# A change to a kernel

A Trainium2 kernel in raw Bass. Each change is traced through the code before it is run; then its result is given, and at the end why.

## The inputs

From the reference program:

~~~python
D_MODEL = 1024
BATCH = 1
SEQ = 512
DEPTH = 2
N_MIXERS = 2
PLE_DIM = 256
CONV_DIM = D_MODEL
CONV_WIDTH = 31
HEAD_DIM = 64
HEADS_PER_GROUP = 8
DILATION_GROUPS = ((128, 1), (512, 4), (2048, 16))
N_GROUPS = len(DILATION_GROUPS)
QKV_DIM = N_GROUPS * HEADS_PER_GROUP * HEAD_DIM
ATTN_OUT_DIM = HEADS_PER_GROUP * HEAD_DIM
BLOCK = 128
ROPE_THETA = 500000.0
ROT_DIM = HEAD_DIM // 4
EPS = 1e-6
NEG_INF = -1e30
N_CONV_LAYERS = (DEPTH + 1) // 2
N_ATTN_LAYERS = DEPTH // 2
OUT_SCALE = (2.0 * DEPTH) ** -0.5
PLE_SCALE = 0.5
DEPTH_2 = 1
CHUNK = 64
ATT_HEADS = 8
ATT_KV_HEADS = 2
ATT_HEAD_DIM = 64
IDX_HEADS = 8
IDX_HEAD_DIM = 64
TOPK_MAX = 256
Q_BLOCK = 128
MLSTM_HEADS = 4
MLSTM_QK_DIM = 64
MLSTM_V_DIM = 128
CONV_WIDTH_2 = 4
MIX_A = ATT_HEADS * ATT_HEAD_DIM
MIX_B = MLSTM_HEADS * MLSTM_V_DIM
D_FF = 2816
D_IN = sum(SPLIT_WIDTHS)
_drawn_inputs = setup_inputs
def setup_inputs(seed=0):
    out = dict(first_inputs(seed))
    for name, value in second_inputs(seed + 1).items():
        if name != "x":
            out[name + "_2"] = value
    return out
def setup_inputs(seed=0):
    import zlib
    import numpy as np
    out = dict(_drawn_inputs(seed))
    spreads = {}
    factors = {'norm_g': 7.191,
     'conv_dw_b': 5.406,
     'conv_ln_g': 8.0,
     'conv_ln_b': 8.0,
     'attn_q_norm': 8.0,
     'attn_k_norm': 8.0,
     'ple_norm_g': 33.731,
     'ffn1_norm_2': 5.276,
     'mix_norm_2': 3.849,
     'q_norm_2': 94.389,
     'k_norm_2': 92.637,
     'idx_k_norm_2': 112.232,
     'conv_b_2': 28.871,
     'b_i_2': 200.0,
     'b_f_2': 39.472,
     'm_head_norm_2': 64.0,
     'ffn2_norm_2': 23.702}
    for name, (base, spread) in spreads.items():
        noise = np.random.default_rng([zlib.crc32(name.encode()), seed]).standard_normal(out[name].shape)
        drawn = base * np.exp(spread * noise) if base else spread * noise
        out[name] = __import__('jax').numpy.asarray(drawn.astype(out[name].dtype))
    for name, factor in factors.items():
        out[name] = (out[name] * factor).astype(out[name].dtype)
    return out
~~~

## The kernel

This version passes the check below. Parts that the changes do not touch are left out, as marked.

~~~python
from collections import defaultdict
from contextlib import ExitStack, contextmanager
import numpy as np
import concourse.bass as bass
from concourse import mybir
P = 128
S = 512
D = 1024
KC = D // P
RING = 4
AHEAD = 3
EPS = 1e-6
NEG = -1e30
TAKEN = -3e38
CONV_W = 31
D_FF = 2816
FF = D_FF // P
HEAD = 64
# ... lines 19 to 38 left out
LINE = 128
PARAM_ROW = -(-NPARAM // LINE) * LINE
# ... lines 41 to 51 stand in the diff
ROUND = 1.5 * 2.0 ** 23
# ... lines 53 to 64 left out
    def at(self, sem, off=0):
        v = self.n.get(sem, 0) + off
        if self.i is not None and self.rate.get(sem, 0):
            if v <= 0 and not isinstance(sem, str):
                raise ValueError(f"a wait in a loop against {v}: {sem.name}")
            return self.i * self.rate[sem] + v
        return v
    def up(self, sem, by=1):
        self.n[sem] = self.n.get(sem, 0) + by
        return self.at(sem)
    @contextmanager
    def repeat(self, eng, times, rates):
        before = dict(self.n)
        self.rate = rates
        with eng.Fori(0, times) as i:
            self.i = i
            yield i
        self.i = None
        made = {s: v - before.get(s, 0) for s, v in self.n.items() if v != before.get(s, 0)}
        if made != {s: r for s, r in rates.items() if r}:
            raise ValueError("rates: " + str({(s if isinstance(s, str) else s.name): r for s, r in made.items()}))
        for s, r in made.items():
            self.n[s] = before.get(s, 0) + r * times
# ... lines 88 to 98 left out
MIX_TILES = (("v", 3), ("kv", 0), ("q", 0), ("o", 0), ("q", 1), ("q", 2), ("o", 1), ("q", 3), ("kv", 2), ("o", 2),
# ... lines 100 to 108 left out
SPARSE_UNITS = [(c, half, b) for b in range(NQ) for c in range(4) for half in range(2)]
# ... lines 110 to 115 left out
def build(nc, weights, x_in, ple_in, pos_in, params_in, consts_in, masks_in, out, spill):
    ctx = ExitStack()
    with ctx:
        def sb(name, shape, dt=F32):
            return ctx.enter_context(nc.sbuf_tensor(name, shape, dt))
        def sem(name):
            return ctx.enter_context(nc.semaphore(name))
        sb("edge", [P, LINE - LINE // 4])
        X = sb("X", [P, KC, S])
        def scope(*specs):
            with ExitStack() as s:
                return [s.enter_context(nc.sbuf_tensor(n, sh, dt)) for n, sh, dt in specs]
        H_hi, H_lo = scope(("H_hi", [P, KC, S], F32R), ("H_lo", [P, KC, S], F32R))
# ... lines 129 to 132 left out
        w_raw = sb("w_raw", [P, RING, D])
        w_hi = sb("w_hi", [P, RING, D], F32R)
        w_lo = sb("w_lo", [P, RING, D])
        par = sb("par", [P, PARAM_ROW])
        con = sb("con", [P, NCONST])
        sq = sb("sq", [P, 2, S])
        tmp = sb("tmp", [P, 2, S])
        var = sb("var", [P, S])
        r0 = sb("r0", [P, S])
        rs = sb("rs", [P, S])
        rx = sb("rx", [P, S])
        ps = ctx.enter_context(nc.psum_tensor("ps", [P, 8, S], F32))
        def const(name, n=P):
            return con[:, CONSTS[name]:CONSTS[name] + n]
        def col(name, j=0, n=1):
            return par[:, PARAMS[name] + j:PARAMS[name] + j + n]
# ... lines 149 to 151 left out
        with ExitStack() as s_first:
# ... lines 153 to 163 left out
            _, _, _, rp = scope(("rp_Y", [P, KC, S], F32), ("rp_G", [P, KC, S], F32), ("rp_raw", [P, 4, S], F32),
                                ("rp", [P, 5, S], F32))
            (at_raw, at_pair, at_mask, at_T, at_SG, at_Sm, at_PT, at_Yh, at_Yl, at_V, at_st) = scope(
                ("at_raw", [P, 12, S], F32), ("at_pair", [P, 2, S], F32), ("at_mask", [P, 4, S], F32),
# ... lines 168 to 174 stand in the diff
                return s_mix.enter_context(nc.sbuf_tensor(n, sh, dt))
            N_hi, N_lo = keep("N_hi", [P, KC, S], F32R), keep("N_lo", [P, KC, S], F32R)
            IW = keep("IW", [P, NQ, LINE // 4], F32)
# ... lines 178 to 180 left out
            with ExitStack() as s_ml:
                ml_U, ml_k, ml_m, ml_h, ml_EB, ml_cT = [s_ml.enter_context(nc.sbuf_tensor(n, sh, F32)) for n, sh in (
# ... lines 183 to 189 left out
        landed = [sem(f"landed{i}") for i in range(RING)]
# ... lines 191 to 195 left out
        hi_done = sem("hi_done")
        lo_landed = [sem(f"lo_landed{i}") for i in range(RING)]
        tile_done = sem("tile_done")
        read_out = sem("read_out")
        ended = {e: sem(f"ended_{e}") for e in ("act", "dve", "pe", "pool")}
        act_chain = sem("act_chain")
        dve_chain = sem("dve_chain")
        gated = sem("gated")
# ... lines 204 to 216 left out
        scaled = sem("scaled")
# ... lines 218 to 231 left out
        tmp_done = sem("tmp_done")
        split_hi = sem("split_hi")
        split_lo = sem("split_lo")
# ... lines 235 to 263 left out
        decay_done = sem("decay_done")
# ... lines 265 to 270 stand in the diff
        def begin(k, stage):
            k.n[tile_done], k.n[read_out] = TILES0[stage], READ0[stage]
        def stage_end(eng, own, k, stage):
            for s, v in k.n.items():
                if stage == 9 and s in (s_done, m_done, e_done, p_done):
                    continue
                if v and s not in (tile_done, read_out, "prep", "tile") and s not in landed + lo_landed:
                    if followed.setdefault((stage, s), v) != v:
                        raise ValueError(f"stage {stage}, {own}: {s.name} {v}, others {followed[stage, s]}")
            if stage not in BARRIERS:
                return
            eng.drain().then_inc(ended[own], 1)
            k.up(ended[own])
            for other in ended:
                if other != own:
                    eng.wait_ge(ended[other], k.up(ended[other]))
# ... lines 287 to 317 left out
        def gate_a(n, width=None):
            t, n = (X, 4 + n) if n < 4 else (ga_late, n - 4)
            return t[:, n, :] if width is None else t[:, n:n + width, :]
        def first_out(t):
            if t == 0:
                return ml_sm[:, :]
            if t < IDX_TILE:
                return ml_U[:, t - 1, :]
            if t == IDX_TILE:
                return ds_kvi[:, 1, :]
            return ds_U[:, t - 2, :] if t < 10 else ml_U[:, t - 6, :]
# ... lines 329 to 335 left out
        def attention_over(k, chunk=(), unit=(), pair=()):
            for kind, sems in (("chunk", chunk), ("unit", unit), ("pair", pair)):
                for s in sems:
                    k.n[s] = k.n.get(s, 0) + TIMES[kind]
        def bank_of(tile):
            return (tile + 3) % 4
# ... lines 342 to 345 left out
        def chunk(t, j):
# ... lines 347 to 352 stand in the diff
            at = 256 * low + 32 * c + CONV_W - 1 - t
# ... lines 354 to 357 left out
        def _(sp):
            for q in (2, 3):
                sp.dma_start(X[:, 2 * q:2 * q + 2, :], x_in[:, 2 * q:2 * q + 2, :]).then_inc(x_loaded[q], 16)
            for u in range(RING):
                sp.dma_start(w_raw[:, u, :], weights[u]).then_inc(landed[u], 16)
            sp.wait_ge(lo_landed[1], 16)
            for q in range(2):
# ... lines 365 to 379 stand in the diff
        def _(pool):
# ... lines 381 to 387 stand in the diff
                pool.wait_ge(y_hi, c + 1)
                pool.dma_start(cv_yl[:, c % 2, PAD:PAD + S], cv_a[:, c % 2, :], accum_op=ALU.add).then_inc(y_lo, 16)
            def channel_sum(c):
# ... lines 391 to 393 left out
                else:
                    pool.wait_ge(sum_landed, 16 * c)
                    pool.dma_start(at_C[:, :], cv_Y[:, c, :], accum_op=ALU.add).then_inc(sum_landed, 16)
# ... lines 397 to 429 left out
        def _(act):
            k = Counts()
            k.up(x_summed)
            def link(instr):
                instr.then_inc(act_chain, 1)
                act.wait_ge(act_chain, k.up(act_chain))
            def copy(out_ap, in_ap):
                return act.activation(out_ap, in_ap, ACT.Copy)
# ... lines 438 to 442 left out
                    act.wait_ge(tile_done, k.at("prep", 1 - RING))
# ... lines 444 to 448 left out
            def prep():
                prep_hi()
                prep_low()
            def prep_rates(tiles, **more):
                return {"prep": tiles, **{landed[s]: 4 * tiles for s in range(RING)}}
# ... lines 454 to 493 left out
            def split(dst, src_slot=None, src=None):
                act.wait_ge(tmp_done, k.up(tmp_done))
                copy(dst, tmp[:, src_slot, :] if src is None else src).then_inc(split_hi, 1)
                k.up(split_hi)
# ... lines 498 to 514 left out
            def adds_to_x(parts, hi, gain, squared=True, between=None, keep=False, ahead=0):
                for u in range(KC):
                    for _ in range(parts if u < KC - ahead else 0):
                        prep()
                    if between is not None:
                        between(u)
                    if squared:
# ... lines 522 to 540 stand in the diff
            begin(k, 0)
            logs()
            act.wait_ge(x_loaded[2], 16)
            act.activation(sq[:, :, :], X[:, 4:6, :], ACT.Square).then_inc(first_squared, 1)
            act.wait_ge(x_loaded[3], 16)
            for j in range(2):
                act.activation(tmp[:, j, :], X[:, 6 + j, :], ACT.Square).then_inc(first_squared, 1)
# ... lines 548 to 749 left out
            begin(k, 6)
# ... lines 751 to 761 stand in the diff
            logs()
            guess(4, 1.0 / D)
# ... lines 764 to 926 left out
            for m in range(4):
                prep()
                act.wait_ge(tmp_done, k.up(tmp_done))
                copy(m_hi[:, 2 * m:2 * m + 2, :], mb[:, 2 * m:2 * m + 2, :]).then_inc(split_hi, 1)
                k.up(split_hi)
                if m == 1:
                    act.dma_start(X[:, 4:8, :], spill[:, 4:8, :]).then_inc(x_back, 16)
            stage_end(act, "act", k, 11)
            begin(k, 12)
# ... lines 936 to 945 stand in the diff
            k = Counts()
            k.up(x_summed)
            def link(instr):
                instr.then_inc(dve_chain, 1)
                dve.wait_ge(dve_chain, k.up(dve_chain))
            def prep():
                k.up("prep")
            def prep_rates(tiles):
                return {"prep": tiles}
# ... lines 955 to 994 left out
            def add_x(m, n, src, scale, made):
                dve.scalar_tensor_tensor(X[:, m:m + n, :], src, scale, X[:, m:m + n, :], ALU.mult, ALU.add)\
                    .then_inc(made, 1)
                dve.wait_ge(made, k.up(made))
            def split(dst, src, hi):
                dve.wait_ge(split_hi, k.up(split_hi))
                dve.tensor_tensor(dst, src, hi.bitcast(F32), ALU.subtract).then_inc(split_lo, 1)
                k.up(split_lo)
# ... lines 1003 to 1023 left out
                    dve.tensor_tensor(tmp[:, v, :], ps[:, bank_of(k.n["prep"] - AHEAD - 1), :], rx[:, :], ALU.mult)\
# ... lines 1025 to 1033 left out
            def adds_to_x(parts, scale, hi, lo, gain, squared=True, between=None, moved=()):
                if squared:
                    link(dve.memset(var[:, :], 0.0))
                def aside(u):
                    for _ in range(parts):
                        prep()
                    if u and squared:
                        split_x(u - 1, 1, hi, lo, gain)
# ... lines 1042 to 1078 stand in the diff
            begin(k, 0)
# ... lines 1080 to 1292 left out
            dve.wait_ge(restored, 16)
# ... lines 1294 to 1303 stand in the diff
                dve.wait_ge(tile_done, TILES0[9] + t + 1)
                dve.tensor_tensor(first_out(t), ps[:, bank_of(TILES0[9] + t), :], rx[:, :], ALU.mult)\
# ... lines 1306 to 1348 left out
            def normalise(u):
                n = P * (SPARSE_UNITS[u][2] + 1)
                dve.wait_ge(e_done, k.up(e_done))
                link(dve.reciprocal(ds_st[:, u, 3:4], ds_st[:, u, 2:3]))
                dve.tensor_scalar(ds_P[:, u % 2, 0:n], ds_P[:, u % 2, 0:n], ds_st[:, u, 3:4], None, ALU.mult)\
                    .then_inc(p_done, 1)
                k.up(p_done)
# ... lines 1356 to 1497 left out
            for m in range(4):
# ... lines 1499 to 1504 left out
                dve.tensor_tensor(y, y, g, ALU.add).then_inc(tmp_done, 1)
                dve.wait_ge(tmp_done, k.up(tmp_done))
                split(m_lo[:, 2 * m:2 * m + 2, :], y, m_hi[:, 2 * m:2 * m + 2, :])
                dve.wait_ge(split_lo, k.at(split_lo))
            stage_end(dve, "dve", k, 11)
            begin(k, 12)
            dve.wait_ge(x_back, 32)
# ... lines 1512 to 1521 stand in the diff
            k = Counts()
            k.up(x_summed)
            def tile(groups, arriving=None, room=None, between=None):
                s = k.n.get("tile", 0) % RING
                k.up("tile")
                pe.wait_ge(lo_landed[s], k.up(lo_landed[s], 16))
                for bank, first, last, blocks in groups:
                    if room is not None and bank in room:
                        pe.wait_ge(read_out, room[bank])
                    for n, (b, x_hi, x_lo) in enumerate(blocks):
# ... lines 1532 to 1536 left out
                        wl = w_lo[:, s, b * P:(b + 1) * P].bitcast(F32R)
                        for q, (w, x) in enumerate(((wh, x_hi), (wh, x_lo), (wl, x_hi))):
                            mm = pe.matmul(ps[:, bank, :], w, x, start=first and n == 0 and q == 0,
                                           stop=last and n == len(blocks) - 1 and q == 2,
                                           skip_group_check=between is not None)
# ... lines 1542 to 1585 left out
            def arrivals(per=1):
                return [k.n[split_lo] - KC // per + 1 + n // per for n in range(KC)]
            def blocks(hi, lo, n=KC, at=0, first=0):
                return [(first + b, hi[:, at + b, :], lo[:, at + b, :]) for b in range(n)]
# ... lines 1590 to 1593 left out
            def pair(hi, lo, arriving=None):
                pe.wait_ge(read_out, k.at(read_out, -1))
                for n in range(2):
                    tile([(bank_of(k.n["tile"]), True, True, blocks(hi, lo))], None if n else arriving)
                k.up(read_out)
# ... lines 1599 to 1609 left out
            def squared(n=KC):
                k.up(x_squared, n)
                k.up(x_summed, n)
            def ple(hi, lo, late, filling, least=(0,) * KC):
                pe.wait_ge(read_out, max(least[1], k.at(read_out, -2)))
                two_tiles([bank_of(k.n["tile"] + n) for n in range(2)], hi, lo, arrivals(), held_back(late, filling), norm)
                k.up(read_out, 2)
                for u in range(2, KC):
# ... lines 1618 to 1643 stand in the diff
                for _ in range(times):
# ... lines 1645 to 1879 left out
            for n in range(4):
                mm = first_projection(n, (3,))
# ... lines 1882 to 1892 left out
            k.up(split_lo, KC)
            stage_end(pe, "pe", k, 5)
            begin(k, 6)
# ... lines 1896 to 1905 stand in the diff
            begin(k, 9)
            def turn_values(h, bank):
# ... lines 1908 to 1910 left out
                for b in range(NQ):
                    mm = pe.transpose(ps[:, bank, b * P:(b + 1) * P], ml_U[:, 4 + h, b * P:(b + 1) * P], ident)
                mm.then_inc(v_turned, 1)
            def index_pairs(b):
                def pair(n):
# ... lines 1916 to 2091 left out
            pe.wait_ge(read_out, max(READ0[12] - 1, k.at(read_out, -2)))
            two_tiles([bank_of(k.n["tile"] + n) for n in range(2)], m_hi, m_lo, arrivals(2), held_back(2, 4))
            k.up(read_out, 2)
            for u in range(2, KC):
                single(m_hi, m_lo, None, READ0[12] - 1 if u < 4 else 0)
            squared()
# ... lines 2098 to 2107 stand in the diff
    return w.reshape(k // P, P, m // P, P).transpose(2, 1, 0, 3)
def _cols(v):
    return np.asarray(v).reshape(-1, P).T
# ... lines 2111 to 2130 left out
def _arrays(x, p, positions, norm_g, conv_w_in, conv_dw, conv_dw_b, conv_ln_g, conv_ln_b, conv_w_out, attn_w_in,
# ... lines 2132 to 2136 left out
    weights = np.zeros((N_TILES, P, D), f)
    at = [0]
    def put(tiles):
# ... lines 2140 to 2159 stand in the diff
            put(first_ple[0:1])
        elif kind == "d":
            diag = np.zeros((1, P, KC, P), f)
# ... lines 2163 to 2173 left out
    put(np.stack([t[n] for c in range(4) for n in [s + c for s in (0, 12, 4, 16, 8, 20, 36, 24, 28, 32)]]))
# ... lines 2175 to 2179 left out
        w, np.cumsum([512, 128, 128, 512, 64, 8, 512, 512, 4, 4, 512, D]), axis=1)
# ... lines 2181 to 2183 left out
    parts = {"v": _tiles(mv), "o": _tiles(mo), "q": _tiles(q[:, heads]),
             "kv": np.concatenate([_tiles(kk), _tiles(kk), _tiles(v)]), "ga": _tiles(ga), "gb": _tiles(gb),
             "pb": wide(w_proj_b_2[0])}
    for part in (small, mx, np.concatenate([ik, ik], axis=1), iq, mv[:, 0:3 * P]):
# ... lines 2188 to 2233 left out
        axis=1).astype(f)
# ... lines 2235 to 2250 left out
~~~

## The check

Each version is built for the chip and then run in the instruction-level simulator with its race detector on. The run must end, and the outputs must be finite and agree with the reference within bounds. A version can fail by a data race, a semaphore race, a deadlock, NaN or inf, wrong values, a read of memory that it has not written, or a refusal by the build. The simulator fills memory that was never written with NaN and refuses most reads of bytes that still belong to an earlier tile. The race detector takes semaphore waits and drains, with what follows from them, as order. Queue order serves between TensorE's matmuls and transposes, except in the row-tile case below; on another engine it does not order a compute instruction's write after an earlier compute instruction's read, whatever the distance. It also counts as data races, when nothing orders them, two engines on one PSUM bank and 32-partition quadrant, reads included; two matmuls from different row tiles of one tiling mode into one bank and quadrant; and two Pool instructions in which different Q7 cores both read or both write the same 16 partitions, the cores being counted from each operand's start partition. A wait on an engine's compute instruction covers its earlier compute instructions. Most reads of SBUF or PSUM bytes last written under another tensor's name are refused, padding included.

## Change 1, to the kernel above

~~~diff
--- before.py
+++ after.py
@@ -41,11 +41,23 @@
 CONSTS = {"ones": 0, "ident": 128, "head_ones": 256, "diag_block": 384, "diag_causal": 512}
 NCONST = 640
 N_TILES = 26 + 3 + 8 + 8 + 40 + 4 + 8 + (2 * FF + 24) + 40 + 8 + 8 + (2 * FF + 24)
-READS = (8, 8, 8, 8, 40, 4, 8, FF, 8, 28, 16, 4, 8, FF, 8)
-TILES = (26, 3, 8, 8, 40, 4, 8, 2 * FF, 24, 28, 16, 4, 8, 2 * FF, 24)
+SPANS = ((0, 8), (8, 16), (16, FF))
+PLAIN = 3
+FFNS = (7, 13)
+FFN_TILES = [e for part, (a, b) in enumerate(SPANS) for e in
+             [(m, half) for m in range(a, b) for half in range(2)] + [("down", part, m) for m in range(KC)]]
+FFN_NO = {e: n for n, e in enumerate(FFN_TILES)}
+JOINS = FF - PLAIN
+QUARTER = D // 2
+HALF = S // 2
+X_STEPS, OPERANDS, PRODUCTS, OUTS, COPIES = 6, 7, 5, 4, 4
+READS = (8, 8, 8, 8, 40, 4, 8, PLAIN + 24, 0, 28, 16, 4, 8, PLAIN + 24, 0)
+TILES = (26, 3, 8, 8, 40, 4, 8, len(FFN_TILES), 0, 28, 16, 4, 8, len(FFN_TILES), 0)
 TILES0 = [sum(TILES[:n]) for n in range(15)]
 READ0 = [4 + sum(READS[:n]) for n in range(15)]
 LAST = 14
+JOINED = {TILES0[stage] + FFN_NO[m, half]: JOINS * f + m - PLAIN
+          for f, stage in enumerate(FFNS) for m in range(PLAIN, FF) for half in range(2)}
 BARRIERS = ()
 PAIR_CLEARED = 1
 PI = 3.1415925
@@ -168,7 +180,13 @@
                 ("at_T", [P, 2, S], F32), ("at_SG", [P, 2, S], F32),
                 ("at_Sm", [P, 2, S], F32), ("at_PT", [P, 2, PT_COLUMNS], F32),
                 ("at_Yh", [P, 4, S], F32R), ("at_Yl", [P, 4, S], F32R), ("at_V", [P, 6, S], F32), ("at_st", [P, 4, 4], F32))
-        mid_hi, mid_lo = scope(("mid_hi", [P, FF, S], F32R), ("mid_lo", [P, FF, S], F32R))
+        mid_hi, mid_lo, B_hi, B_lo, w_sum, s_hi, s_lo = scope(
+            ("mid_hi", [P, KC, S], F32R), ("mid_lo", [P, KC, S], F32R), ("B_hi", [P, 3, 2 * S], F32R),
+            ("B_lo", [P, 3, 2 * S], F32R), ("w_sum", [P, 4 * QUARTER], F32), ("s_hi", [P, 2, 3 * QUARTER], F32R),
+            ("s_lo", [P, 2, 3 * QUARTER], F32R))
+        _, x_first, _, x_second = scope(
+            ("mid_first", [P, PLAIN, S], F32), ("x_first", [P, 4, S], F32), ("mid_second", [P, KC - 4, S], F32),
+            ("x_second", [P, 4, S], F32))
         m_hi, m_lo = scope(("m_hi", [P, KC, S], F32R), ("m_lo", [P, KC, S], F32R))
         with ExitStack() as s_mix:
             def keep(n, sh, dt):
@@ -265,6 +283,15 @@
         kq_made = sem("kq_made")
         kq_done = sem("kq_done")
         sums_made = sem("sums_made")
+        x_ready = sem("x_ready")
+        operand_hi = sem("operand_hi")
+        operand_lo = sem("operand_lo")
+        w_summed = sem("w_summed")
+        sum_hi = sem("sum_hi")
+        sum_lo = sem("sum_lo")
+        product_done = sem("product_done")
+        product_kept = sem("product_kept")
+        outs_made = sem("outs_made")
         h_done = sem("h_done")
         block = ctx.enter_context(nc.Block())
         followed = {}
@@ -347,6 +374,27 @@
             return t[:, bass.ds(j, 1), :]
         def flat(ap):
             return ap.rearrange("p a b -> p (a b)")
+        def join_no(f, m):
+            return JOINS * f + m - PLAIN
+        def join_tile(f, m):
+            return TILES0[FFNS[f]] + FFN_NO[m, 0]
+        def part_of(m):
+            return max(PLAIN, SPANS[m // KC][0]), SPANS[m // KC][1]
+        def half(t, m):
+            return t[:, HALF * (m % 2):HALF * (m % 2) + HALF]
+        def region(m, i):
+            bank, at = {0: (4, 0), 5: (4, 1), 2: (5, 0), 4: (5, 1)}[i]
+            return ps[:, bank + 2 * (m % 2), HALF * at:HALF * at + HALF]
+        def quarter(r, n):
+            return (x_first, x_second)[r][:, :, HALF * n:HALF * n + HALF]
+        def operand(high, i):
+            if i < 3:
+                return (B_hi if high else B_lo)[:, i, :].rearrange("p (b s) -> p b s", b=4)
+            return (H_hi if high else H_lo)[:, 2 * (i - 3):2 * (i - 3) + 2, :].rearrange("p a (b s) -> p (a b) s", b=2)
+        def raw_operand(i):
+            return quarter(*((0, 0), (1, 0), (1, 1), (0, 1), (1, 1), (1, 0), (0, 0))[i])
+        def quarters(t, first, n=1):
+            return t[:, QUARTER * first:QUARTER * (first + n)]
         def running_sums(c):
             return (cv_acc, tmp)[c % 2]
         def tap_col(low, c, t):
@@ -365,15 +413,13 @@
                 sp.dma_start(pl_raw[:, 2 * q:2 * q + 2, :], ple_in[q]).then_inc(ple_loaded, 16)
             sp.dma_start(par[:, PARAMS["w_mq"]:NPARAM], params_in[:, PARAMS["w_mq"]:NPARAM]).then_inc(late_loaded, 16)
             n_tiles = sum(TILES)
-            with sp.Fori(1, n_tiles // RING) as i:
-                for u in range(RING):
-                    sp.wait_ge(lo_landed[u], 16 * i)
-                    sp.dma_start(w_raw[:, u, :], weights[RING * i + u]).then_inc(landed[u], 16)
-            for n in range(n_tiles // RING * RING, n_tiles + AHEAD):
+            for n in range(RING, n_tiles + AHEAD):
                 sp.wait_ge(lo_landed[n % RING], 16 * (n // RING))
+                if n - RING in JOINED:
+                    sp.wait_ge(w_summed, JOINED[n - RING] + 1)
                 sp.dma_start(w_raw[:, n % RING, :], weights[n % N_TILES]).then_inc(landed[n % RING], 16)
             for m in range(KC):
-                sp.wait_ge(read_out, READ0[LAST] + m + 1)
+                sp.wait_ge(read_out, READ0[LAST] - KC + m + 1)
                 sp.dma_start(out[:, m:m + 1, :], X[:, m:m + 1, :]).then_inc(stored, 16)
             sp.wait_ge(stored, 16 * KC)
         @block.gpsimd
@@ -381,7 +427,8 @@
             def low(n):
                 u = n % RING
                 pool.wait_ge(hi_done, n + 1)
-                pool.dma_start(w_lo[:, u, :], w_raw[:, u, :], accum_op=ALU.add).then_inc(lo_landed[u], 16)
+                width = QUARTER if n in JOINED and n - 1 in JOINED and JOINED[n - 1] == JOINED[n] else D
+                pool.dma_start(w_lo[:, u, 0:width], w_raw[:, u, 0:width], accum_op=ALU.add).then_inc(lo_landed[u], 16)
             pool.dma_start(con[:, P:NCONST], consts_in[:, P:NCONST]).then_inc(con_loaded, 16)
             first = TILES0[4] + AHEAD + 1
             def y_low(c):
@@ -522,19 +569,103 @@
                         new_x(u, 1, hi, gain, read_out)
                     if keep:
                         act.dma_start(spill[:, u:u + 1, :], X[:, u:u + 1, :]).then_inc(x_kept, 16)
-            def ffn_up():
+            def prep_quarter():
+                n = k.n["prep"]
+                u = n % RING
+                act.wait_ge(landed[u], k.up(landed[u], 16))
+                act.wait_ge(tile_done, n + 1 - RING)
+                copy(w_hi[:, u, 0:QUARTER], w_raw[:, u, 0:QUARTER])
+                act.activation(w_lo[:, u, 0:QUARTER].bitcast(F32R), w_raw[:, u, 0:QUARTER], ACT.Copy, scale=-1.0)\
+                    .then_inc(hi_done, 1)
+                k.up("prep")
+            def ffn(f, last_adds):
+                base = TILES0[FFNS[f]]
+                def prep_next():
+                    no = k.n["prep"] - base
+                    if no < len(FFN_TILES) and FFN_TILES[no][0] != "down" and FFN_TILES[no][0] >= PLAIN and FFN_TILES[no][1]:
+                        prep_quarter()
+                    else:
+                        prep()
+                def x_high(i, steps):
+                    act.wait_ge(x_ready, X_STEPS * f + steps)
+                    copy(operand(True, i), raw_operand(i)).then_inc(operand_hi, 1)
+                def silu(m):
+                    act.activation(sq[:, m % 2, :], sq[:, m % 2, :], ACT.Silu).then_inc(gated, 1)
+                    k.up(gated)
+                def plain_silu(m):
+                    act.wait_ge(scaled, k.up(scaled))
+                    silu(m)
+                def mid_high(m):
+                    act.wait_ge(tmp_done, k.up(tmp_done))
+                    copy(mid_hi[:, m % KC, :], tmp[:, m % 2, :]).then_inc(split_hi, 1)
+                    k.up(split_hi)
+                def sums_high(m):
+                    no = join_no(f, m)
+                    act.wait_ge(w_summed, no + 1)
+                    if no >= 2:
+                        act.wait_ge(product_done, PRODUCTS * (no - 1))
+                    copy(s_hi[:, m % 2, :], quarters(w_sum, 0, 3)).then_inc(sum_hi, 1)
+                def fourth_high(m):
+                    u = (join_tile(f, m) + 1) % RING
+                    copy(quarters(w_hi[:, u, :], 1), quarters(w_sum, 3)).then_inc(sum_hi, 1)
+                def keep(m, to, of, product):
+                    act.wait_ge(product_done, PRODUCTS * join_no(f, m) + product)
+                    copy(half(to, m), region(m, of)).then_inc(product_kept, 1)
+                def period(m):
+                    a, b = part_of(m)
+                    keep(m, var, 0, 1)
+                    if m > a:
+                        mid_high(m - 1)
+                    keep(m, r0, 5, 3)
+                    if m + 1 < b:
+                        sums_high(m + 1)
+                    keep(m, rs, 0, 4)
+                    if m + 1 < b:
+                        fourth_high(m + 1)
+                    act.wait_ge(tile_done, join_tile(f, m) + 1)
+                    copy(half(rx, m), region(m, 4)).then_inc(product_kept, 1)
+                    prep_next()
+                    prep_next()
+                    act.wait_ge(outs_made, OUTS * join_no(f, m) + 2)
+                    silu(m)
                 logs()
                 guess(4, 1.0 / D)
-                with k.repeat(act, FF // 2, {scaled: 2, tmp_done: 2, gated: 2, split_hi: 2, **prep_rates(4)}) as i:
-                    for j in range(2):
-                        prep()
-                        act.wait_ge(scaled, k.up(scaled))
-                        act.activation(sq[:, j, :], sq[:, j, :], ACT.Silu).then_inc(gated, 1)
-                        k.up(gated)
-                        prep()
-                        act.wait_ge(tmp_done, k.up(tmp_done))
-                        copy(chunk(mid_hi, 2 * i + j), tmp[:, j:j + 1, :]).then_inc(split_hi, 1)
-                        k.up(split_hi)
+                act.preload_act_table_set("silu_and_others")
+                prep_next()
+                x_high(0, 1)
+                plain_silu(0)
+                prep_next()
+                x_high(1, 2)
+                x_high(2, 2)
+                mid_high(0)
+                prep_next()
+                plain_silu(1)
+                prep_next()
+                mid_high(1)
+                prep_next()
+                sums_high(PLAIN)
+                fourth_high(PLAIN)
+                plain_silu(2)
+                prep_next()
+                act.wait_ge(tile_done, base + 2 * PLAIN)
+                x_high(3, 3)
+                x_high(4, 4)
+                mid_high(2)
+                x_high(5, 5)
+                x_high(6, 6)
+                prep_next()
+                for part, (a, b) in enumerate(SPANS):
+                    for m in range(max(a, PLAIN), b):
+                        period(m)
+                    mid_high(b - 1)
+                    if part < 2:
+                        for m in range(KC):
+                            prep_next()
+                            if m == 5:
+                                sums_high(b)
+                                fourth_high(b)
+                k.n[read_out] = READ0[FFNS[f] + 1] - KC
+                last_adds()
             for q in (0, 1):
                 act.dma_start(X[:, 2 * q:2 * q + 2, :], x_in[:, 2 * q:2 * q + 2, :]).then_inc(x_loaded[q], 16)
             act.dma_start(par[:, 0:PARAMS["w_mq"]], params_in[:, 0:PARAMS["w_mq"]]).then_inc(par_loaded, 16)
@@ -751,11 +882,8 @@
             ple(H_hi, "ffn1")
             stage_end(act, "act", k, 6)
             begin(k, 7)
-            ffn_up()
-            stage_end(act, "act", k, 7)
-            begin(k, 8)
             act.wait_ge(restored, 16)
-            adds_to_x(3, H_hi, "mix", keep=True)
+            ffn(0, lambda: adds_to_x(1, H_hi, "mix", keep=True, ahead=1))
             stage_end(act, "act", k, 8)
             begin(k, 9)
             prep()
@@ -936,10 +1064,7 @@
             adds_to_x(1, H_hi, "ffn2")
             stage_end(act, "act", k, 12)
             begin(k, 13)
-            ffn_up()
-            stage_end(act, "act", k, 13)
-            begin(k, 14)
-            adds_to_x(3, None, None, squared=False)
+            ffn(1, lambda: adds_to_x(1, None, None, squared=False, ahead=1))
             stage_end(act, "act", k, 14)
         @block.vector
         def _(dve):
@@ -1042,37 +1167,159 @@
                     if between is not None:
                         between(u)
                 for u in range(KC):
-                    bank = bank_of(k.n["prep"] - AHEAD) if parts == 1 else u % 4
+                    bank = bank_of(k.n["prep"] - AHEAD) if parts else u % 4
                     if u < len(moved):
                         bank += moved[u]
-                    first = parts == 1 and u < KC - 1
+                    first = parts and u < KC - 1
                     if not first:
                         aside(u)
-                    dve.wait_ge(tile_done, k.up(tile_done, parts))
+                    dve.wait_ge(tile_done, k.up(tile_done))
                     add_x(u, 1, ps[:, bank:bank + 1, :], scale, read_out)
                     if first:
                         aside(u)
                 if squared:
                     split_x(KC - 1, 1, hi, lo, gain)
-            def ffn_up():
+            def ffn(f, gain, last_adds):
+                base = TILES0[FFNS[f]]
+                def x_low(i):
+                    dve.wait_ge(operand_hi, OPERANDS * f + i + 1)
+                    dve.tensor_tensor(operand(False, i), raw_operand(i), operand(True, i).bitcast(F32), ALU.subtract)\
+                        .then_inc(operand_lo, 1)
+                def normalise(r):
+                    for c in range(4 * r, 4 * r + 4):
+                        instr = dve.scalar_tensor_tensor((x_first, x_second)[r][:, c % 4, :], X[:, c, :], col(gain, c), rx[:, :], ALU.mult, ALU.mult)
+                    instr.then_inc(x_ready, 1)
+                    dve.wait_ge(x_ready, X_STEPS * f + r + 1)
+                def plain_gate(m):
+                    dve.wait_ge(tile_done, base + 2 * m + 1)
+                    dve.tensor_tensor(sq[:, m % 2, :], ps[:, 2 * m % 4, :], rx[:, :], ALU.mult).then_inc(scaled, 1)
+                    k.up(scaled)
+                def plain_up(m):
+                    dve.wait_ge(tile_done, base + 2 * m + 2)
+                    dve.tensor_tensor(tmp[:, m % 2, :], ps[:, 2 * m % 4 + 1, :], rx[:, :], ALU.mult).then_inc(read_out, 1)
+                    dve.wait_ge(read_out, k.up(read_out))
+                def multiply(m):
+                    dve.wait_ge(gated, k.up(gated))
+                    dve.tensor_tensor(tmp[:, m % 2, :], sq[:, m % 2, :], tmp[:, m % 2, :], ALU.mult).then_inc(tmp_done, 1)
+                    dve.wait_ge(tmp_done, k.up(tmp_done))
+                def mid_low(m):
+                    split(mid_lo[:, m % KC, :], tmp[:, m % 2, :], mid_hi[:, m % KC, :])
+                def sources(m):
+                    n = join_tile(f, m)
+                    first, second = w_raw[:, n % RING, :], w_raw[:, (n + 1) % RING, :]
+                    return quarters(second, 0), quarters(first, 1), quarters(second, 1), quarters(first, 0)
+                def first_sums(m):
+                    n = join_tile(f, m)
+                    for t in (n, n + 1):
+                        dve.wait_ge(landed[t % RING], 16 * (t // RING + 1))
+                    a11, a12, a21, a22 = sources(m)
+                    dve.tensor_tensor(quarters(w_sum, 1), a21, a22, ALU.subtract).then_inc(dve_chain, 1)
+                    k.up(dve_chain)
+                    dve.tensor_tensor(quarters(w_sum, 0), a11, a21, ALU.subtract)
+                def last_sums(m):
+                    a11, a12, a21, a22 = sources(m)
+                    dve.wait_ge(dve_chain, k.at(dve_chain))
+                    link(dve.tensor_tensor(quarters(w_sum, 2), quarters(w_sum, 1), a11, ALU.subtract))
+                    dve.tensor_tensor(quarters(w_sum, 3), a12, quarters(w_sum, 2), ALU.add).then_inc(w_summed, 1)
+                def sums_low(m):
+                    dve.wait_ge(sum_hi, 2 * join_no(f, m) + 1)
+                    dve.tensor_tensor(s_lo[:, m % 2, :], quarters(w_sum, 0, 3), s_hi[:, m % 2, :].bitcast(F32),
+                                      ALU.subtract).then_inc(sum_lo, 1)
+                def fourth_low(m):
+                    u = (join_tile(f, m) + 1) % RING
+                    dve.wait_ge(sum_hi, 2 * join_no(f, m) + 2)
+                    dve.tensor_tensor(quarters(w_lo[:, u, :], 1).bitcast(F32R), quarters(w_sum, 3),
+                                      quarters(w_hi[:, u, :], 1).bitcast(F32), ALU.subtract).then_inc(sum_lo, 1)
+                def out(m, to, n, a, b):
+                    dve.tensor_tensor(to[:, m % 2, HALF * n:HALF * n + HALF], a, b, ALU.add).then_inc(outs_made, 1)
+                def first_out(m):
+                    dve.wait_ge(product_done, PRODUCTS * join_no(f, m) + 2)
+                    dve.wait_ge(product_kept, COPIES * join_no(f, m) + 1)
+                    out(m, sq, 0, half(var, m), region(m, 2))
+                def second_out(m):
+                    dve.wait_ge(tile_done, join_tile(f, m) + 2)
+                    dve.wait_ge(product_kept, COPIES * join_no(f, m) + 3)
+                    out(m, sq, 1, half(rs, m), region(m, 5))
+                def last_outs(m):
+                    dve.wait_ge(product_done, PRODUCTS * join_no(f, m) + 5)
+                    out(m, tmp, 1, half(r0, m), region(m, 0))
+                    dve.wait_ge(product_kept, COPIES * join_no(f, m) + 4)
+                    out(m, tmp, 0, region(m, 0), half(rx, m))
+                    dve.wait_ge(outs_made, OUTS * join_no(f, m) + 4)
+                def period(m):
+                    a, b = part_of(m)
+                    if m > a:
+                        last_outs(m - 1)
+                    if m + 1 < b:
+                        first_sums(m + 1)
+                    if m > a:
+                        multiply(m - 1)
+                    if m + 1 < b:
+                        last_sums(m + 1)
+                    if m > a:
+                        mid_low(m - 1)
+                    first_out(m)
+                    if m + 1 < b:
+                        sums_low(m + 1)
+                    second_out(m)
+                    if m + 1 < b:
+                        fourth_low(m + 1)
+                def t_operand(i, a, b, op, step):
+                    if op is None:
+                        instr = dve.scalar_tensor_tensor(raw_operand(i), a, -1.0, b, ALU.mult, ALU.subtract)
+                    else:
+                        instr = dve.tensor_tensor(raw_operand(i), a, b, op)
+                    instr.then_inc(x_ready, 1)
+                    dve.wait_ge(x_ready, X_STEPS * f + step)
                 newton(4, 1.0 / D, rx)
-                with k.repeat(dve, FF // 2, {scaled: 2, read_out: 2, tmp_done: 2, gated: 2, split_hi: 2, split_lo: 2,
-                                             tile_done: 4, **prep_rates(4)}) as i:
-                    for j in range(2):
-                        prep()
-                        dve.wait_ge(tile_done, k.up(tile_done))
-                        dve.tensor_tensor(sq[:, j, :], ps[:, bank_of(k.n["prep"] - AHEAD - 1), :], rx[:, :],
-                                          ALU.mult).then_inc(scaled, 1)
-                        k.up(scaled)
-                        prep()
-                        dve.wait_ge(tile_done, k.up(tile_done))
-                        dve.tensor_tensor(tmp[:, j, :], ps[:, bank_of(k.n["prep"] - AHEAD - 1), :], rx[:, :],
-                                          ALU.mult).then_inc(read_out, 1)
-                        dve.wait_ge(read_out, k.up(read_out))
-                        dve.wait_ge(gated, k.up(gated))
-                        dve.tensor_tensor(tmp[:, j, :], sq[:, j, :], tmp[:, j, :], ALU.mult).then_inc(tmp_done, 1)
-                        k.up(tmp_done)
-                        split(chunk(mid_lo, 2 * i + j), tmp[:, j:j + 1, :], chunk(mid_hi, 2 * i + j))
+                normalise(0)
+                plain_gate(0)
+                plain_up(0)
+                normalise(1)
+                multiply(0)
+                x_low(0)
+                mid_low(0)
+                t_operand(3, quarter(0, 1), quarter(0, 0), ALU.subtract, 3)
+                plain_gate(1)
+                plain_up(1)
+                x_low(1)
+                x_low(2)
+                multiply(1)
+                mid_low(1)
+                t_operand(4, quarter(1, 1), quarter(0, 1), None, 4)
+                t_operand(5, quarter(1, 1), quarter(1, 0), ALU.add, 5)
+                t_operand(6, quarter(1, 1), quarter(0, 0), ALU.subtract, 6)
+                first_sums(PLAIN)
+                last_sums(PLAIN)
+                plain_gate(2)
+                sums_low(PLAIN)
+                fourth_low(PLAIN)
+                plain_up(2)
+                x_low(3)
+                x_low(4)
+                multiply(2)
+                mid_low(2)
+                x_low(5)
+                x_low(6)
+                for part, (a, b) in enumerate(SPANS):
+                    for m in range(max(a, PLAIN), b):
+                        period(m)
+                    last_outs(b - 1)
+                    multiply(b - 1)
+                    mid_low(b - 1)
+                    if part < 2:
+                        for m in range(KC):
+                            dve.wait_ge(tile_done, base + FFN_NO["down", part, m] + 1)
+                            add_x(m, 1, ps[:, m % 4:m % 4 + 1, :], 0.5, read_out)
+                            if m == 4:
+                                first_sums(b)
+                                last_sums(b)
+                            if m == 6:
+                                sums_low(b)
+                                fourth_low(b)
+                k.n[tile_done] = base + FFN_NO["down", 2, 0]
+                last_adds()
+                k.up("prep", len(FFN_TILES))
             for _ in range(4):
                 dve.drain().then_inc(read_out, 1)
             dve.drain().then_inc(x_summed, 1)
@@ -1294,10 +1541,7 @@
             ple(pl_P1, H_hi, H_lo, "ffn1")
             stage_end(dve, "dve", k, 6)
             begin(k, 7)
-            ffn_up()
-            stage_end(dve, "dve", k, 7)
-            begin(k, 8)
-            adds_to_x(3, 0.5, H_hi, H_lo, "mix")
+            ffn(0, "ffn1", lambda: adds_to_x(0, 0.5, H_hi, H_lo, "mix"))
             stage_end(dve, "dve", k, 8)
             begin(k, 9)
             def first_raw(t):
@@ -1512,10 +1756,7 @@
             adds_to_x(1, 1.0, H_hi, H_lo, "ffn2")
             stage_end(dve, "dve", k, 12)
             begin(k, 13)
-            ffn_up()
-            stage_end(dve, "dve", k, 13)
-            begin(k, 14)
-            adds_to_x(3, 0.5, None, None, None, squared=False)
+            ffn(1, "ffn2", lambda: adds_to_x(0, 0.5, None, None, None, squared=False))
             stage_end(dve, "dve", k, 14)
         @block.tensor
         def _(pe):
@@ -1618,26 +1859,65 @@
                     single(hi, lo, None, least[u])
                 squared()
                 k.up(split_lo, KC)
-            def down(first, last_pair):
-                for m in range(KC):
-                    pe.wait_ge(read_out, max(first if m // 2 % 2 == last_pair // 2 else first - 1, k.at(read_out, -3)))
-                    for part in range(3):
-                        n = min(KC, FF - KC * part)
-                        made = [k.n[split_lo] - FF + 1 + KC * part + b for b in range(n)]
-                        tile([(m % 4, part == 0, part == 2, blocks(mid_hi, mid_lo, n=n, at=KC * part))],
-                             None if m else made)
-                    k.up(read_out)
-            def up():
-                for u in range(2):
+            def ffn(f):
+                stage = FFNS[f]
+                def product(m, w, wl, i, of, begins):
+                    for b in range(4):
+                        at = slice(b * P, (b + 1) * P)
+                        xh, xl = operand(True, i)[:, b, :], operand(False, i)[:, b, :]
+                        for q, (a, x) in enumerate(((w[:, at], xh), (w[:, at], xl), (wl[:, at].bitcast(F32R), xh))):
+                            mm = pe.matmul(region(m, of), a, x, start=begins and b == 0 and q == 0,
+                                           stop=b == 3 and q == 2, skip_group_check=True)
+                    return mm
+                def joined(m):
+                    no = join_no(f, m)
+                    first, second = k.n["tile"] % RING, (k.n["tile"] + 1) % RING
+                    k.up("tile", 2)
+                    first_lo, second_lo = k.up(lo_landed[first], 16), k.up(lo_landed[second], 16)
+                    def tile_quarter(u, n):
+                        return quarters(w_hi[:, u, :], n), quarters(w_lo[:, u, :], n)
+                    def sums(n):
+                        return quarters(s_hi[:, m % 2, :], n), quarters(s_lo[:, m % 2, :], n)
+                    def x_operand(i):
+                        pe.wait_ge(operand_lo, OPERANDS * f + i + 1)
+                    pe.wait_ge(lo_landed[second], second_lo)
+                    x_operand(0)
+                    if no >= 2:
+                        pe.wait_ge(outs_made, OUTS * (no - 1))
+                    product(m, *tile_quarter(second, 0), 0, 0, True).then_inc(product_done, 1)
+                    pe.wait_ge(lo_landed[first], first_lo)
+                    x_operand(1)
+                    product(m, *tile_quarter(first, 1), 1, 2, True).then_inc(product_done, 1)
+                    pe.wait_ge(sum_lo, 2 * no + 1)
+                    x_operand(3)
+                    product(m, *sums(1), 3, 5, True).then_inc(product_done, 1)
+                    pe.wait_ge(product_kept, COPIES * no + 1)
+                    x_operand(4)
+                    product(m, *sums(2), 4, 0, False).then_inc(product_done, 1)
+                    x_operand(5)
+                    product(m, *tile_quarter(first, 0), 5, 4, True).then_inc(tile_done, 1)
+                    pe.wait_ge(product_kept, COPIES * no + 2)
+                    pe.wait_ge(sum_lo, 2 * no + 2)
+                    product(m, *tile_quarter(second, 1), 2, 5, False).then_inc(tile_done, 1)
+                    pe.wait_ge(product_kept, COPIES * no + 3)
+                    x_operand(6)
+                    product(m, *sums(0), 6, 0, False).then_inc(product_done, 1)
+                for m in range(PLAIN):
                     pe.wait_ge(read_out, k.at(read_out, -1))
-                    tile([(bank_of(k.n["tile"]), True, True, blocks(H_hi, H_lo))], None if u else arrivals())
-                    if u == 0:
+                    tile([(bank_of(k.n["tile"]), True, True, blocks(H_hi, H_lo))], None if m else arrivals())
+                    if m == 0:
                         norm()
                     tile([(bank_of(k.n["tile"]), True, True, blocks(H_hi, H_lo))])
                     k.up(read_out)
-                with k.repeat(pe, FF // 2 - 1, {"tile": 4, read_out: 2, **{lo: 16 for lo in lo_landed}}):
-                    for u in range(2):
-                        pair(H_hi, H_lo)
+                made = k.n[split_lo]
+                for part, (a, b) in enumerate(SPANS):
+                    for m in range(max(a, PLAIN), b):
+                        joined(m)
+                    adds = READ0[stage] + PLAIN + KC * part
+                    for m in range(KC):
+                        pe.wait_ge(read_out, adds + max(0, m - 3))
+                        tile([(m % 4, True, True, blocks(mid_hi, mid_lo, n=b - a))],
+                             None if m else [made + a + n + 1 for n in range(b - a)])
                 k.up(split_lo, FF)
             begin(k, 0)
             def keep_running(times):
@@ -1896,10 +2176,7 @@
             ple(G_hi, G_lo, 4, 4, [READ0[6] - 1] * 2 + [READ0[6]] * 2 + [0] * 4)
             stage_end(pe, "pe", k, 6)
             begin(k, 7)
-            up()
-            stage_end(pe, "pe", k, 7)
-            begin(k, 8)
-            down(READ0[8], bank_of(TILES0[8] - 2))
+            ffn(0)
             squared()
             k.up(split_lo, KC)
             stage_end(pe, "pe", k, 8)
@@ -2098,10 +2375,7 @@
             k.up(split_lo, KC)
             stage_end(pe, "pe", k, 12)
             begin(k, 13)
-            up()
-            stage_end(pe, "pe", k, 13)
-            begin(k, 14)
-            down(READ0[14], bank_of(TILES0[14] - 2))
+            ffn(1)
             stage_end(pe, "pe", k, 14)
 def _tiles(w):
     k, m = w.shape
@@ -2140,20 +2414,21 @@
         n, width = len(tiles), tiles.reshape(len(tiles), P, -1).shape[2]
         weights[at[0]:at[0] + n, :, :width] = tiles.reshape(n, P, width)
         at[0] += n
-    def paired(a, b):
-        return np.stack([_tiles(a), _tiles(b)], axis=1).reshape(-1, P, a.shape[0])
     def wide(w):
         t = _tiles(w)
         per = KC // t.shape[2]
         return t.reshape(-1, per, P, t.shape[2], P).transpose(0, 2, 1, 3, 4)
-    def long(w):
-        t = _tiles(w)
-        full = np.zeros((t.shape[0], P, 3 * KC, P), f)
-        full[:, :, :t.shape[2]] = t
-        return full.reshape(t.shape[0], P, 3, D).transpose(0, 2, 1, 3).reshape(-1, P, D)
     def ffn(gate, up, down):
-        put(paired(gate[0], up[0]))
-        put(long(down[0]))
+        g, u, d = _tiles(gate[0]), _tiles(up[0]), _tiles(down[0])
+        h = KC // 2
+        for a, b in SPANS:
+            for m in range(a, b):
+                if m < PLAIN:
+                    put(np.stack([g[m], u[m]]))
+                else:
+                    put(np.stack([np.concatenate([u[m][:, h:], g[m][:, h:]], axis=1),
+                                  np.concatenate([g[m][:, :h], u[m][:, :h]], axis=1)]))
+            put(d[:, :, a:b])
     t, first_ple = _tiles(conv_w_in[0]), wide(ple_w_proj[0])
     for kind, c in CONV_ORDER:
         if kind == "p":
~~~

### Trace

Step 1. Hunks in order.
- Constants: the FFN tile order becomes three spans (0..8, 8..16, 16..22). `PLAIN = 3` units stay ordinary and 19 are "joined". READS and TILES are recounted.
- Buffers: `mid_hi`/`mid_lo` shrink to KC rows; `B_hi`, `B_lo`, `w_sum`, `s_hi`, `s_lo`, `x_first`, `x_second` are new.
- Nine semaphores, among them `product_done`, `product_kept`, `outs_made`.
- Helpers: `region` maps products to PSUM banks 4 to 7; `operand`, `raw_operand` and `quarters` slice SBUF.
- Sync: the load loop is unrolled, with an extra wait on `w_summed`; the store wait is re-based.
- Pool: the low-part DMA covers only a quarter for the second tile of a joined pair.
- Activation, Vector, Tensor: `ffn` replaces `ffn_up`, `up` and `down`.
- Host: weight packing per span.

Step 2. Counts. FFN_TILES has 44 + 24 = 68 entries, equal to the old 2·FF + 24, so N_TILES holds. READS gives 3 + 24 = 27: three `plain_up` increments, 16 from the inner `add_x` calls and 8 from `last_adds`. READ0[LAST] − KC is the start of the last eight adds, because READS[14] = 0. These counts agree.

Step 3. Loads. Is a raw slot refilled before Vector has summed it? `pool.wait_ge(hi_done, n + 1)` covers the Activation read, and `sp.wait_ge(w_summed, JOINED[n - RING] + 1)` covers the Vector read, for both tiles of a pair. `last_sums` increments `w_summed` after all four sums, and a wait on a compute instruction covers earlier compute instructions on its engine. This is ordered.

Step 4. Operands. Are `H_hi`/`H_lo` overwritten by operands 3 to 6 while the plain tiles still read them? Activation first executes `act.wait_ge(tile_done, base + 2 * PLAIN)`, which is all six plain tiles, and `x_low` writes `H_lo` only after `operand_hi`. This closes. For `raw_operand(3)`, quarter (0,1) is written by `t_operand` before it is split; each step is waited on through `x_ready`. The shapes are consistent: four blocks of 256 columns, viewed `p b s`.

Step 5. The product algebra. The sums are A21+A22 (carried with signs in `w_sum` 1), then its difference with A11, and so on: the seven-product scheme of Winograd. The Tensor order in `joined(m)` is:
- P1 to region 0, begins True;
- P2 to region 2, True;
- sums(1)·T1 to region 5, True;
- sums(2)·T2 to region 0, False;
- A22·T4 to region 4, True;
- the fourth sum's product to region 5, False;
- sums(0)·T3 to region 0, False.

`second_out` adds `half(rs, m)` to region 5, and `rs` is region 0 after the fourth product. The scheme therefore needs region 0 to hold P1 plus the fourth product.

Step 6. Banks. `ps` is [P, 8, S] in fp32, so one bank is 512 columns. HALF = 256. `{0: (4, 0), 5: (4, 1), 2: (5, 0), 4: (5, 1)}` puts regions 0 and 5 in one bank and regions 2 and 4 in another. For m = 3, the first joined unit, m % 2 = 1: regions 0 and 5 are the halves of bank 6, and 2 and 4 are the halves of bank 7. All 128 partitions are used, so every quadrant is shared.

Step 7. Does anything keep Activation's reads of bank 6 apart from Tensor's writes there? Take m = 3, no = 0.
- Activation: `keep(m, var, 0, 1)` waits `product_done` ≥ 1 and reads region 0, bank 6, then raises `product_kept` to 1.
- Tensor: after P1 and P2 it waits `sum_lo` ≥ 1 and `operand_lo` ≥ 4, then writes region 5, bank 6. The wait `product_kept` ≥ 1 stands after this product, so it cannot order it. `sum_lo` = 1 comes from `sums_low(PLAIN)`, which depends on `sums_high(PLAIN)`, issued by Activation before `period(3)`. `operand_lo` ≥ 4 is `x_low(3)`, also ahead of `period(3)`. No edge leads from the copy to the third product.

The next copy is plainer. `keep(m, r0, 5, 3)` starts on `product_done` ≥ 3 and reads region 5, bank 6. Tensor goes straight on to the fourth product, which writes region 0, bank 6, after waiting only for `product_kept` ≥ 1 and `operand_lo` ≥ 5. The wait `product_kept` ≥ 2 comes two products later. The read starts exactly when that write stream starts.

Step 8. Vector on bank 7. `first_out` reads region 2 after `product_done` ≥ 2 and `product_kept` ≥ 1. The fifth product writes region 4 in the same bank after `x_operand(5)` alone; `outs_made` is waited on only for unit no − 2. This too is unordered. A middle unit, m = 10 (no = 7), uses banks 4 and 5 with the same waits, `product_kept` ≥ 29 before the fourth product. The last, m = 21 (no = 18), repeats it in banks 6 and 7. `rs` is copied from region 0 on `product_done` ≥ 5·no + 4 while the sixth product may write region 5; that product waits for the second copy, not the third.

Disjoint columns do not help: the PSUM page of the Trainium skill says that two engines on one bank and quadrant collide whatever the columns, and the check counts it as a data race.

Step 9. Values as a second question. The third product's first matmul has `start=True` in bank 6. The same PSUM page says that this clears the written-bits of the whole 2 KiB bank in the written quadrants. Region 0's bits, set by P1, are then clear, so the fourth product with `start=False` overwrites P1 instead of adding. `rs` would lack P1, and both outputs built on region 0 and `rs` would be wrong. The seventh product adds properly onto the fourth, since no start falls between them in that bank. The fault is finite and silent, and shows at the comparison.

Step 10. Remaining places. Deadlock: Tensor's third copy wait (`product_kept` ≥ 4·no + 3) follows the fourth product, which feeds it; `fourth_high` needs `w_summed`, given before Vector's `first_out`; no cycle appears. The down tiles use banks 0 to 3, away from the joined units. Read-back through `first_out` and `second_out` is waited on before Activation's `silu`. Buffer overlaps depend on scope lines partly left out, so no sum is formed.

Step 11. Weighing. Two faults come from the shared banks. The unordered bank accesses of steps 7 and 8 arise in the first joined unit and need no particular schedule, as no semaphore path exists. The lost P1 of step 9 would be seen only when outputs are compared. The forecast is that the race detector stops on a PSUM bank conflict between TensorE writes and a ScalarE or VectorE read in the first FFN; wrong values are the second candidate.

Verdict before the run: it fails with a data race (chance of passing: 4 in 100).

### Result

The version failed with a data race.

~~~text
PsumBankConflict: PSUM bank conflict (core 0): Activation READ(ps) and the earlier PE WRITE(ps) both use PSUM bank 6, partitions 0-31, and nothing orders them: the earlier instruction is PE instruction #3436 and engine Activation is only synchronized with PE instructions through #3412.
Prior Instruction I-12919 :  PE Matmult out=[dt.float32@ps_set+3328:[[4096, 128], [1, 256]]] in=[dt.float32r@H_hi_set+768:[[4096, 128], [1, 256]], dt.float32r@s_lo_set+2432:[[3072, 128], [1, 128]]] start_tensor_calc=False stop_tensor_calc=True tile_size=(128, 128) tile_position=(0, 0)  update:S[product_done]++1
Current Instruction I-2853 : ACT Activation wait:S[product_done]>=1 out=[dt.float32@var_set+256:[[512, 128], [1, 256]]] in=[dt.float32@ps_set+3072:[[4096, 128], [1, 256]], 0, 1, 0] func=ActivationFunctionType.Copy  update:S[product_kept]++1
~~~

## Trying a fix

Step 7 found this fault: PE #3436 is unit 3's third product (offset 3328, region 5), and Activation's copy of region 0 (offset 3072, bank 6) waits only for `product_done` ≥ 1, PE #3412. One bank per region cures steps 7 to 9, with all previous outs awaited.

~~~diff
--- before.py
+++ after.py
@@ -384,6 +384,5 @@
             return t[:, HALF * (m % 2):HALF * (m % 2) + HALF]
         def region(m, i):
-            bank, at = {0: (4, 0), 5: (4, 1), 2: (5, 0), 4: (5, 1)}[i]
-            return ps[:, bank + 2 * (m % 2), HALF * at:HALF * at + HALF]
+            return ps[:, {0: 4, 5: 5, 2: 6, 4: 7}[i], 0:HALF]
         def quarter(r, n):
             return (x_first, x_second)[r][:, :, HALF * n:HALF * n + HALF]
@@ -1883,6 +1882,6 @@
                     pe.wait_ge(lo_landed[second], second_lo)
                     x_operand(0)
-                    if no >= 2:
-                        pe.wait_ge(outs_made, OUTS * (no - 1))
+                    if no >= 1:
+                        pe.wait_ge(outs_made, OUTS * no)
                     product(m, *tile_quarter(second, 0), 0, 0, True).then_inc(product_done, 1)
                     pe.wait_ge(lo_landed[first], first_lo)
~~~

Within a unit, every later write to a region already waits for its copy, and no other region's `start` clears its bits. Across units, `last_outs` waits for all four copies, so `outs_made` ≥ 4·no frees all four banks. That Vector call needs only the previous unit, so no cycle appears. Unit 3 now begins in bank 4, which `newton` reads before `x_low(0)`. The main risk is a second fault in left-out buffer scopes. Chance of passing: 77 in 100.

The patched version passed the check.

The run confirms that the two hunks together pass; neither was run alone, and the patched version was not run on a chip. The patch cures the fault. It gives up alternating bank pairs: a unit's first product now waits for all four outs of the unit before. "Unit 3 now begins in bank 4, which `newton` reads" rests on left-out lines: likely. "needs only the previous unit" fits only the waits inside `last_outs`. In `period(m)` Vector reaches `last_outs(m - 1)` after `fourth_low(m)`, which needs the weight sums of unit m but none of its products, so the conclusion of no cycle holds.

## Why change 1 failed

The deciding rule is bank × quadrant, not address: the PSUM page of the Trainium skill states it for a TensorE write against a ScalarE read, disjoint columns included.

Before the change `ffn_up` had Vector read each tile from a bank of its own after `tile_done`, and Tensor waited on `read_out` before reusing banks.

A run on a chip can meet this fault: where such accesses overlap in time, the page measures a collision error and mostly wrong read data.

The trace in hindsight. Step 7 decided it, with its first pair, the `var` copy against the third product. Steps 6 and 8 hold.

Two details are false. Step 5, "The sums are A21+A22": `w_sum` 1 is `a21, a22, ALU.subtract`, so a21 − a22. Step 9, "both outputs built on region 0 and `rs`": three of the four use them, `second_out` through `rs` and both in `last_outs` through region 0.

Step 9's second fault was not run to a comparison here. The patched version does not have it, since region 5 has its own bank. The `r0`, `rs` and bank 7 pairs of steps 7 and 8 follow from the printed waits but were not reported. Step 10 formed no space sum, with scopes left out; the patched version passed the check with those scopes unchanged.

To carry over. When a change puts several matmul products into one PSUM bank on the same 32-partition quadrants, check that waits order each read of one product against every other engine's access to that bank and quadrant, not only to its own columns, and check whether a `start=True` there clears the bits of a sum that is still open.
